# A change to a kernel

A Trainium2 kernel in raw Bass. Each change is traced through the code before it is run; then its result is given, and at the end why.

## The inputs

From the reference program:

~~~python
D_MODEL = 1024
BATCH = 1
SEQ = 256
DEPTH = 1
DEC_BATCH = 8
DEC_SEQ = 1
PAST_LEN = 2048
PAGE_SIZE = 128
MIX_W = D_MODEL
CONV_W = MIX_W // 2
CONV_GROUPS = 4
CONV_K = 3
RET_W = MIX_W // 2
RET_HEADS = 4
RET_HD = RET_W // RET_HEADS
RET_CHUNK = 128
ROPE_BASE = 10000.0
PROJ_W = 3 * CONV_W + 4 * RET_W
N_EXPERTS = 32
TOP_K = 4
D_FF = D_MODEL
SWIGLU_LIMIT = 7.0
SWIGLU_ALPHA = 1.702
EXPERT_BLOCK = 128
RMS_EPS = 1e-6
GN_EPS = 1e-5
kernel_name = "hymba_conv_retention_moe_step"
_drawn_inputs = setup_inputs
def setup_inputs(seed: int = 0) -> dict:
    key = jax.random.key(seed)
    ks = jax.random.split(key, 20)
    f32 = jnp.float32
    nrm = lambda k, s, sc: jax.random.normal(k, s, f32) * sc
    return {
        "x_prompt": nrm(ks[0], (BATCH, SEQ, D_MODEL), 1.0),
        "x_sample": nrm(ks[1], (DEC_BATCH, DEC_SEQ, D_MODEL), 1.0),
        "state_conv": nrm(ks[2], (DEPTH, DEC_BATCH, CONV_K - 1, CONV_W), 1.0),
        "state_ret": nrm(ks[3], (DEPTH, DEC_BATCH, RET_HEADS, RET_HD, RET_HD), 0.5),
        "norm_mix": 1.0 + nrm(ks[4], (DEPTH, D_MODEL), 0.02),
        "w_in": nrm(ks[5], (DEPTH, D_MODEL, PROJ_W), D_MODEL ** -0.5),
        "conv_w": nrm(ks[6], (DEPTH, CONV_K, CONV_W), CONV_K ** -0.5),
        "ret_norm": 1.0 + nrm(ks[7], (DEPTH, RET_W), 0.02),
        "w_out": nrm(ks[8], (DEPTH, MIX_W, D_MODEL), MIX_W ** -0.5),
        "norm_ffn": 1.0 + nrm(ks[9], (DEPTH, D_MODEL), 0.02),
        "w_router": nrm(ks[10], (DEPTH, D_MODEL, N_EXPERTS), D_MODEL ** -0.5),
        "b_router": nrm(ks[11], (DEPTH, N_EXPERTS), 0.01),
        "w_up": nrm(ks[12], (DEPTH, N_EXPERTS, D_MODEL, 2 * D_FF), D_MODEL ** -0.5),
        "b_up": nrm(ks[13], (DEPTH, N_EXPERTS, 2 * D_FF), 0.01),
        "w_down": nrm(ks[14], (DEPTH, N_EXPERTS, D_FF, D_MODEL), D_FF ** -0.5),
        "b_down": nrm(ks[15], (DEPTH, N_EXPERTS, D_MODEL), 0.01),
        "norm_final": 1.0 + nrm(ks[16], (D_MODEL,), 0.02),
    }
def setup_inputs(seed=0):
    import zlib
    import numpy as np
    out = dict(_drawn_inputs(seed))
    spreads = {}
    factors = {'ret_norm': 4.154, 'b_router': 2.799, 'b_up': 8.0, 'b_down': 22.117, 'norm_final': 8.176}
    for name, (base, spread) in spreads.items():
        noise = np.random.default_rng([zlib.crc32(name.encode()), seed]).standard_normal(out[name].shape)
        drawn = base * np.exp(spread * noise) if base else spread * noise
        out[name] = __import__('jax').numpy.asarray(drawn.astype(out[name].dtype))
    for name, factor in factors.items():
        out[name] = (out[name] * factor).astype(out[name].dtype)
    return out
~~~

## The kernel

This version passes the check below. Parts that the changes do not touch are left out, as marked.

~~~python
from contextlib import ExitStack
import concourse.bass as bass
from concourse import mybir
F32 = mybir.dt.float32
BF16 = mybir.dt.bfloat16
I32 = mybir.dt.int32
U32 = mybir.dt.uint32
ALU = mybir.AluOpType
ACT = mybir.ActivationFunctionType
AX = mybir.AxisListType
P = 128
D = 1024
SEQ = 256
NS = 8
T = SEQ + NS
# ... lines 16 to 18 left out
HD = 128
CHUNK = 128
PROJ = 7 * 512
E = 32
TOP = 4
FF = 1024
KT = D // P
# ... lines 26 to 35 left out
FIRST = CPR + 1
# ... lines 37 to 44 left out
def hybrid_layer(nc, x_prompt, x_sample, state_conv, state_ret, norm_mix, w_in, conv_w, ret_norm, w_out,
# ... lines 46 to 54 left out
    with ExitStack() as top:
# ... lines 56 to 59 left out
        def sem(name):
            return top.enter_context(nc.semaphore(name))
# ... lines 62 to 64 left out
        ident = sb("ident", [P, P])
        slots = sb("slots", [P, P])
        minus_half = sb("minus_half", [P, 1])
        x_tok = sb("x_tok", [P, CT, D])
        h_tok = sb("h_tok", [P, CT, D])
        vec = sb("vec", [P, 112])
# ... lines 71 to 80 left out
        tri_b = sb("tri_b", [P, 2, P], BF16)
# ... lines 82 to 85 left out
        bank = top.enter_context(nc.psum_tensor("bank", [P, 8, 512], F32))
        xn1 = shared[:, 0:D]
        xn2, rest2 = h_tok[32:32 + NS, 2, :], h_tok[64:64 + NS, 2, :]
        PIECE2 = (32, 64, 0)
        xn_p = x_tok[:].rearrange("p c d -> p (c d)").bitcast(BF16).rearrange("p (c a d) -> p c a d", c=2, a=3)
# ... lines 91 to 100 left out
        out_done = sem("out_done")
# ... lines 102 to 105 left out
        place = {chunk: s for s, chunk in enumerate(stream)}
# ... lines 107 to 126 left out
        with ExitStack() as ph:
# ... lines 128 to 139 left out
            carved[0] = 2 * FF
# ... lines 141 to 145 left out
            w_rt = lay(6176, KT, E)
            xnt = lay(0, KT, T)
            square = lay(5280, 7, P)
# ... lines 149 to 157 left out
            state = ring_a[:, FIRST - 1, :].rearrange("p (d e) -> p d e", e=HD)
            outer = ring_a[:, FIRST - 2, :].rearrange("p (d e) -> p d e", e=HD)
            sample32 = h_tok[0:HEADS * NS, 0, 0:3 * HD].rearrange("p (a d) -> p a d", a=3)
            k_part = h_tok[:, 1, 0:32]
            q_part = h_tok[:, 1, 32:64]
            v_part = h_tok[:, 1, 64:64 + HD]
            o_part = h_tok[:, 1, 192:192 + HD]
            scores = h_tok[:, 2, :].rearrange("p (c h n) -> p c h n", c=2, h=HEADS)
# ... lines 166 to 171 stand in the diff
            mids = h_tok[:, 1, 320:320 + 2 * HEADS]
            state_mids = h_tok[:, 1, 328:328 + HEADS]
            o_mid = h_tok[:, 1, 332:333]
            diag = h_tok[:, 1, 0:T]
            ones = h_tok[:, 1, 512:512 + P]
# ... lines 177 to 180 left out
            b_rt = lay(6720, E)
            UPPER, MEAN, ONES, DECAY = 0, 1, 2, 3
            HTS, COUNT, BUP = 4, 7, (7, 2)
            PART, LOGIT, RANK = (1, 1, 1), ((0, 0), (1, W), (7, 0)), (4, 4, 5)
            ABOVE, EVERY = 0, 1
            HT0, HT1 = (5, 7), (5, 0, 2)
            C1 = (3, 6)
            stack = lay(6432, E)
            parts = [lay(3808 + 128 * c, TOK[c][1]) for c in range(CT)]
            wo_slot = [ring_b[:, pair, at:at + 2 * FF].rearrange("p (k w) -> p k w", k=4)
                       for pair in (0, 2) for at in (0, 2 * FF)]
            decay = square[:, DECAY:DECAY + HEADS, :]
            x_in = [sem(f"x_in{c}") for c in range(CT)]
            const_in = sem("const_in")
# ... lines 195 to 200 stand in the diff
            g_chain = sem("g_chain")
            ssq_done = sem("ssq_done")
            diag_ready = sem("diag_ready")
            rows_t = sem("rows_t")
# ... lines 205 to 210 stand in the diff
            xt_dve = sem("xt_dve")
            proj_psum = sem("proj_psum")
            proj_out = sem("proj_out")
# ... lines 214 to 258 left out
            tri_ready = sem("tri_ready")
            bu_in = sem("bu_in")
# ... lines 261 to 266 left out
            w_rt_ready = sem("w_rt_ready")
# ... lines 268 to 281 left out
            BU = (64, 96)
# ... lines 283 to 362 left out
            def store_states(sp):
# ... lines 364 to 366 left out
                sp.dma_start(ret_sample[0].rearrange("b h (x d) e -> (b h x) d e", x=4), state).then_inc(state_out, 16)
                sp.wait_ge(ncv_rows, 1)
                sp.dma_start(conv_prompt[0, 0], nc_rows[0:2, :]).then_inc(out_done, 16)
                sp.dma_start(conv_sample[0, :, 1, :], nc_rows[2:2 + NS, :]).then_inc(out_done, 16)
            H, Y, X, HT, C = 0, 2, 3, 4, 6
# ... lines 372 to 389 left out
            def each_overflow(eng, greatest, body, at_round=None, after=None):
                k = eng.alloc_register(f"rounds_{eng.engine.name}")
                eng.reg_mov(k, 0)
                with eng.If(greatest > CAP):
                    with eng.Fori(1, OVER) as r:
                        if at_round is not None:
                            at_round(r)
                        with eng.Fori(0, E) as e:
                            count = eng.value_load(counts[0:1, bass.ds(e, 1)], min_val=0, max_val=T)
                            with eng.If(count > r * CAP):
# ... lines 400 to 405 left out
            def _(sp):
                sp.dma_start(x_tok[:, 0, :], x_prompt[0, 0:P]).then_inc(x_in[0], 16)
                sp.dma_start(x_tok[:, 1, :], x_prompt[0, P:SEQ]).then_inc(x_in[1], 16)
# ... lines 409 to 412 left out
                sp.dma_start(rows[24:88, :], state_conv[0].rearrange("b j (m p) -> (b j m) p", p=P)).then_inc(rows_in, 16)
# ... lines 414 to 416 left out
                sp.dma_start(square[:], c_square[:, 1:8, :]).then_inc(const_in, 16)
                sp.dma_start(rope[:], c_rope).then_inc(const_in, 16)
                sp.dma_start(xi[:], c_xi[:, 0:HEADS, :]).then_inc(const_in, 16)
                sp.dma_start(zeta[:], c_xi[:, HEADS, 0:HEADS]).then_inc(const_in, 16)
# ... lines 421 to 432 stand in the diff
                        sp.dma_start(w_ring[:, j % 2], mix_src(j)).then_inc(win[j % 2], 16)
                    else:
                        i = j - 2 * len(ORDER)
# ... lines 436 to 441 stand in the diff
                            sp.wait_ge(summed, 5)
                        elif j == 15:
# ... lines 444 to 454 stand in the diff
                                 hs_part[32 * g:32 * g + NS, :].rearrange("p (n t) -> p n t", n=2)).then_inc(hs_in, 16)
                def fill(s, at, done):
                    sp.dma_start(ring(s)[:, at], chunk_src(stream[s])[:, at]).then_inc(done, 16)
                sp.wait_ge(wo_psum, 3)
                fill(FIRST, slice(0, 4 * FF), landed[FIRST])
                sp.wait_ge(wo_psum, 4)
                fill(FIRST + 2, slice(0, 2 * FF), half_in[0])
                sp.wait_ge(wo_psum, 6)
                fill(FIRST + 2, slice(2 * FF, 4 * FF), landed[FIRST + 2])
                sp.wait_ge(third, 1)
                fill(FIRST + 1, slice(0, 4 * FF), landed[FIRST + 1])
                sp.wait_ge(state1_out, 16)
                for s in range(RING, LAST):
                    if s < RING + HALVES:
                        sp.wait_ge(half_used, s - RING + 1)
                        fill(s, slice(0, 2 * FF), half_in[s - RING + 1])
                        sp.wait_ge(mm_done, s - RING + 1)
                        fill(s, slice(2 * FF, 4 * FF), landed[s % RING])
# ... lines 473 to 481 left out
                    if s >= LAST - 2:
                        for c in range(2):
                            sp.dma_start(ring(s)[:, c * 2 * FF:(c + 1) * 2 * FF].rearrange("p (k n) -> p k n", k=4),
# ... lines 485 to 488 left out
                sp.dma_start(g_fin[:], norm_final.rearrange("(a d) -> a d", a=1)
                             .partition_broadcast(P)[:, 0, :]).then_inc(late_in, 16)
# ... lines 491 to 495 left out
                for c in range(2):
                    sp.wait_ge(fin_ready, c + 1)
                    sp.wait_ge(fin_rows, c + 1)
                    sp.dma_start(y_prompt[0, c * P:(c + 1) * P, :], h_tok[:, c, :]).then_inc(stored, 16)
                sp.wait_ge(fin_ready, 3)
                sp.wait_ge(fin_rows, 3)
                sp.dma_start(y_sample.rearrange("b s d -> (b s) d"), h_tok[0:NS, 2, :]).then_inc(stored, 16)
                sp.wait_ge(stored, 48)
                sp.wait_ge(out_done, 16 * 3)
            @block.gpsimd
            def _(pool):
                pool.memset(minus_half[:], -0.5).then_inc(g_chain, 1)
                chain = [1]
                def root(out, in_, eps, n):
                    chain[0] += 1
                    pool.tensor_scalar(out, in_, eps, None, ALU.add).then_inc(g_chain, 1)
                    pool.wait_ge(g_chain, chain[0])
                    return pool.tensor_tensor(out, out, minus_half[0:n].broadcast_to(list(out.shape)), ALU.pow)
                def scale(summed, at):
                    for i, c in enumerate(FIRST_IN):
# ... lines 516 to 521 left out
                def summed_squares(out, a, b):
                    chain[0] += 1
                    pool.tensor_tensor(small[:, out:out + 1], small[:, a:a + 1], small[:, b:b + 1], ALU.add).then_inc(g_chain, 1)
# ... lines 525 to 533 left out
                pool.tensor_scalar(small[:, 7:8], small[:, 7:8], RMS_EPS, None, ALU.add).then_inc(g_chain, 1)
# ... lines 535 to 539 left out
                for c in range(CT):
                    pool.wait_ge(comb_added, CT * (E - 1) + c + 1)
                    n = TOK[c][1]
                    pool.tensor_tensor(weighted[c], h_tok[0:n, c, 0:512], g_fin[0:n, 0:512],
                                       ALU.mult).then_inc(fin_weighted, 1)
                def last_root(c0, c1, i):
                    pool.wait_ge(fin_ssq, c1)
                    pool.tensor_tensor(st[:, 6 + c0:6 + c1], st[:, c0:c1], st[:, 3 + c0:3 + c1], ALU.add).then_inc(fin_chain, 1)
# ... lines 548 to 550 left out
                pool.wait_ge(fin_eps, 1)
                last_root(0, 1, 0)
                last_root(1, CT, 1)
            @block.tensor
# ... lines 555 to 560 stand in the diff
                for i, c in enumerate(FIRST_IN):
                    n = TOK[c][1]
                    pe.wait_ge(x_in[c], 16)
                    for half in range(2):
# ... lines 565 to 570 stand in the diff
                        slot = i // 2 % 2
                        if i == 0:
                            pe.wait_ge(win_half, 16)
                        elif m % 2 == 0:
# ... lines 575 to 593 left out
                def run(j):
                    for _ in project(j):
# ... lines 596 to 601 left out
                for _ in range(3):
# ... lines 603 to 611 left out
                pe.wait_ge(const_in, 16 * 5)
# ... lines 613 to 711 left out
                def part_logits(c, ks):
                    n = TOK[c][1]
                    at = P if c == 2 else 0
                    for k in ks:
                        g = k % 4
                        mm = pe.matmul(bank[g * E:(g + 1) * E, PART[c], at:at + n], w_rt[:, k, :], h_t[c][:, k, 0:n],
# ... lines 718 to 720 left out
                def logits(c):
                    n = TOK[c][1]
                    b, at = LOGIT[c]
                    mm = pe.matmul(bank[0:n, b, at:at + E], parts[c], stack, start=True, stop=(c != 1))
                    if c != 1:
                        mm.then_inc(lg_psum, 1)
                def whole_logits(ks):
                    b, at = LOGIT[1]
                    for k in ks:
                        mm = pe.matmul(bank[:, b, at:at + E], h_t[1][:, k, :], w_rt[:, k, :], start=False, stop=(k == KT - 1))
                    if KT - 1 in ks:
                        mm.then_inc(lg_psum, 1)
                def turn_bias(js):
                    for j in js:
                        mm = pe.transpose(bank[:, BUP[j // 4], j % 4 * 2 * E:(j % 4 + 1) * 2 * E],
                                          x_tok[BU[0]:P, 2, j:j + KT * P - KT + 1:KT], ident[BU[0]:P, BU[0]:P])
                    return mm
                def rank(c, which, of, start, stop):
                    return pe.matmul(bank[:, RANK[c], 0:E], tri_b[:, which, :],
# ... lines 740 to 752 left out
                pe.wait_ge(w_rt_ready, 2)
# ... lines 754 to 760 left out
                for k in range(KT):
                    mm = turn(bank[:, HTS, k * NS:(k + 1) * NS], h_tok[0:NS, 2, k * P:(k + 1) * P], NS)
# ... lines 763 to 772 left out
                pe.wait_ge(tri_ready, 1)
                rank(0, ABOVE, 0, True, True).then_inc(rank_psum, 1)
# ... lines 775 to 789 left out
                rank(2, ABOVE, 2, True, False)
                rank(2, EVERY, 0, False, True).then_inc(rank_psum, 1)
                def keep_clock(count):
                    for _ in range(count):
                        pe.matmul(bank[:, BUP[0], W:2 * W], xn_p[:, 0, 0, 0:P], xn_p[:, 0, 0, 0:W], start=True, stop=True)
                def gather_first(parts, halves, start, stop):
                    for p in halves:
                        for i, (marks, rows) in enumerate(parts):
                            for half in range(2):
                                at = half * 512 + p * W
                                mm = pe.matmul(bank[half * CAP:(half + 1) * CAP, C1[p], 0:W], marks, rows[:, at:at + W],
# ... lines 801 to 807 stand in the diff
                pe.wait_ge(third, 1)
                gather_first([(pick_b[:, 0, :], xn_p[:, 0, a, :]) for a in range(3)], range(2), True, False)
                rank(1, EVERY, 0, True, False)
                rank(1, EVERY, 2, False, False)
# ... lines 812 to 817 stand in the diff
                keep_clock(1)
                pe.wait_ge(pick_in, 3)
                pe.wait_ge(xn_ready, 3)
                gather_first([(pick[:, 0, :], xn1)], (0,), False, True).then_inc(first_half, 1)
                gather_first([(pick[:, 0, :], xn1)], (1,), False, True).then_inc(xg_psum, 1)
                def count_marks():
                    for i, c in enumerate((0, 2, 1)):
                        mm = pe.matmul(bank[:, COUNT, W:W + E], tri_b[:, EVERY, :], mask[:, c, :], start=(i == 0), stop=(i == CT - 1))
                    mm.then_inc(rank_psum, 1)
                def turn_first(p):
                    for j in (2 * p, 2 * p + 1):
# ... lines 829 to 834 stand in the diff
                turn_bias(range(0, 4))
                def gather(n):
                    pe.wait_ge(pick_ready, n)
                    if not isinstance(n, int):
# ... lines 839 to 848 left out
                    for i, (marks, rows) in enumerate(parts):
                        for half in range(2):
                            mm = pe.matmul(bank[half * CAP:(half + 1) * CAP, X, :], marks, rows[:, half * 512:(half + 1) * 512],
                                           start=(i == 0), stop=(i == len(parts) - 1))
                    mm.then_inc(xg_psum, 1)
                def turn_x(n):
                    pe.wait_ge(xg_copied, n + 1)
                    for j in range(4):
                        mm = pe.transpose(bank[:, X, j * P:(j + 1) * P], xg[:, j:j + 4 * P - 3:4], ident[:])
                    mm.then_inc(xt_psum, 1)
                def turn_marks(n, gathered):
# ... lines 860 to 863 left out
                    for c, (t0, m) in enumerate(TOK):
                        mm = pe.transpose(bank[:, X, t0:t0 + m], gated_pick[0:m, c, :], ident[0:m, 0:m])
                    mm.then_inc(spread_psum, 1)
                def up(n, j, src):
                    x = xs[:, n % 2 if isinstance(n, int) else 0, j, :]
                    for b in range(2):
                        for half in range(2):
                            mm = pe.matmul(bank[half * CAP:(half + 1) * CAP, up_bank(n) + b, :].rearrange("q (k p) -> q p k", k=KT), x,
                                           src[:, half * FF + b * 512:half * FF + (b + 1) * 512],
                                           start=(j == 0), stop=(j == KT - 1))
                    return mm
                def turn_h(n):
# ... lines 876 to 878 left out
                    for j in range(KT):
                        mm = pe.transpose(bank[:, HT + j // 4, j % 4 * P:(j % 4 + 1) * P], h_rows[:, j * P:(j + 1) * P],
                                          ident[:])
# ... lines 882 to 889 left out
                def part(s, j):
                    return ring(s)[:, j % 2 * 2 * FF:(j % 2 + 1) * 2 * FF]
# ... lines 892 to 962 left out
                def await_half(s, half):
# ... lines 964 to 966 left out
                    if half == halved and s - 1 not in pairs:
                        r, count = signal[s]
                        pe.wait_ge(landed[r], count)
# ... lines 970 to 1030 left out
                def downs_last():
                    pe.wait_ge(act_ready, E)
                    for p in range(2):
                        s = place["d", E - 1, p]
                        r, count = signal[s]
                        pe.wait_ge(landed[r], count)
# ... lines 1037 to 1076 left out
            def _(act):
                act.dma_start(ident[:], c_square[:, 0, :]).then_inc(ident_in, 16)
                act.dma_start(rows[0:8, :], norm_mix.rearrange("a (k p) -> (a k) p", p=P)).then_inc(norm_in, 16)
                act.dma_start(x_tok[0:NS, 2, :], x_sample.rearrange("b s d -> (b s) d")).then_inc(x_in[2], 16)
# ... lines 1081 to 1098 left out
                nc.scalar.activation(vec[:, 8:96], bank[:, 7, 8:96], ACT.Copy).then_inc(vec_ready, 1)
# ... lines 1100 to 1109 left out
                for b in range(4):
                    act.wait_ge(kv_tok_psum, b + 1)
                    for h in range(HEADS):
                        dst = k_tok[:, b, h, :] if b < 2 else v_tok[:, (b - 2) * HEADS + h, :]
                        ins = nc.scalar.activation(dst, bank[:, 4 + b, h * HD:(h + 1) * HD], ACT.Copy,
                                                   scale=zeta[:, h:h + 1] if b < 2 else 1.0)
                    ins.then_inc(kv_tok, 1)
# ... lines 1117 to 1188 left out
                act.wait_ge(out_done, 16 * 3)
# ... lines 1190 to 1209 left out
                def gather_out(n):
# ... lines 1211 to 1213 left out
                    nc.scalar.activation(xg[:], bank[:, X, :], ACT.Copy).then_inc(xg_copied, 1)
# ... lines 1215 to 1244 left out
                def square_part(p, c, done):
                    n = TOK[c][1]
                    nc.scalar.activation(sig[0:n].rearrange("p j s -> p (j s)"), h_tok[0:n, c, p * 512:(p + 1) * 512],
# ... lines 1248 to 1299 left out
                for c in range(CT):
# ... lines 1301 to 1303 left out
                    nc.scalar.activation(h_tok[0:n, c, 0:512], weighted[c], ACT.Copy,
                                         scale=st[0:n, 6 + c:7 + c]).then_inc(fin_rows, 1)
            @block.vector
            def _(dve):
                chain = [0]
                def link(ins):
                    chain[0] += 1
# ... lines 1311 to 1316 stand in the diff
                nc.vector.memset(ones, 1.0).then_inc(eps_ready, 1)
                dve.wait_ge(norm_turned, 1)
                nc.vector.tensor_copy(vec[:, 0:8], bank[:, 2, 0:8]).then_inc(norm_turned, 1)
                def weigh_norm(out, in_, k0, k1, n, count):
                    dve.wait_ge(xt_psum1, count)
                    tt(out, in_, vec[:, k0:k1].rearrange("p (k a) -> p k a", a=1).broadcast_to([P, k1 - k0, n]),
                       ALU.mult).then_inc(xt_dve, 1)
# ... lines 1324 to 1330 left out
                dve.wait_ge(ident_in, 16)
                for i, c in enumerate(FIRST_IN):
                    t0, n = TOK[c]
                    dve.wait_ge(scale_ready, i + 1)
                    ts(diag[0:n, t0:t0 + n], ident[0:n, 0:n], small[0:n, 3 + c:4 + c], None, ALU.mult).then_inc(diag_ready, 1)
                dve.wait_ge(rstd_spread, 2)
                dve.wait_ge(xt_dve, 5)
                tt(xnt[:], x_raw[:], rstd_row.rearrange("p (a t) -> p a t", a=1).broadcast_to([P, KT, T]),
                   ALU.mult).then_inc(xt_dve, 1)
                for m in range(4):
                    dve.wait_ge(proj_psum, m + 1)
# ... lines 1342 to 1356 stand in the diff
                    tt(tmp[0:64], t[64:128], sin[64:128], ALU.mult).then_inc(v_chain, 1)
                    link(tt(tmp[64:128], t[0:64], sin[0:64], ALU.mult))
                    link(tt(t[:, :, :], t[:, :, :], cos, ALU.mult))
                    if scaled:
                        link(tt(t[:, :, :], t[:, :, :], tmp[:, :, :], ALU.add))
                        ts(t[:, :, :], t[:, :, :], HD ** -0.5, None, ALU.mult).then_inc(rotated, 1)
                        dve.wait_ge(rotated, 1)
                    else:
                        tt(t[:, :, :], t[:, :, :], tmp[:, :, :], ALU.add).then_inc(rotated, 1)
# ... lines 1366 to 1371 left out
                rotate(qr, False)
                tt(q_xi, qr[:, :, CHUNK:2 * CHUNK], xi[:], ALU.mult).then_inc(rotated, 1)
                link(nc.vector.memset(u_pad[:, :, 0:2], 0.0))
                dve.wait_ge(proj_out, 12)
# ... lines 1376 to 1381 stand in the diff
                    stt(out=out, in0=total.rearrange("p (g a) -> p g a", a=1).broadcast_to([P, n, HD]), scalar=-1.0 / HD,
                        in1=in_, op0=ALU.mult, op1=ALU.add).then_inc(done, 1)
                dve.wait_ge(kv_tok, 4)
                less_mean(v_mid, v_tok, mids, 2 * HEADS, v_mid_ready)
                every = [P, HD // 4, HD]
                dve.wait_ge(parts_in, 48)
                link(tt(outer, k_part.rearrange("p (d a) -> p d a", a=1).broadcast_to(every),
                        v_part.rearrange("p (a e) -> p a e", a=1).broadcast_to(every), ALU.mult))
                dve.wait_ge(state_in, 16)
                stt(out=state, in0=state, scalar=route[:, E + CT + HEADS * NS:E + CT + HEADS * NS + 1], in1=outer,
                    op0=ALU.mult, op1=ALU.add).then_inc(snew, 1)
                dve.wait_ge(snew, 1)
                link(tt(outer, state, q_part.rearrange("p (d a) -> p d a", a=1).broadcast_to(every), ALU.mult))
                for c in range(2):
                    dve.wait_ge(sc_psum, c + 1)
                    tt(scores[:, c], bank[:, 6 + c, :].rearrange("p (h n) -> p h n", h=HEADS), decay,
                       ALU.mult).then_inc(sc_ready, 1)
                for i, d in enumerate((16, 8, 4, 2, 1)):
                    if i:
                        dve.wait_ge(summed, i)
                    tt(outer[:, 0:d] if d > 1 else o_part.rearrange("p (a e) -> p a e", a=1), outer[:, 0:d],
                       outer[:, d:2 * d], ALU.add).then_inc(summed, 1)
# ... lines 1404 to 1406 left out
                for m in range(4):
                    dve.wait_ge(proj_out, 16)
                    dve.wait_ge(proj_psum, 16 + m + 1)
                    tt(u_pad[:, m, 2:SEQ + 2], mix_in[:, m, 0:SEQ], bank[:, m, 0:SEQ], ALU.mult).then_inc(v_chain, 1)
                    tt(u_s[:, m, :], mix_in[:, m, SEQ:T], bank[:, m, SEQ:T], ALU.mult).then_inc(xc_used, 1)
# ... lines 1412 to 1422 left out
                for h in range(HEADS):
                    ins = stt(out=state1[:, h, :], in0=state1[:, h, :], scalar=float(gammas[h][1]),
                              in1=bank[:, 7, h * P:(h + 1) * P], op0=ALU.mult, op1=ALU.add)
                ins.then_inc(s2_ready, 1)
                cw = lambda j, m: vec[:, 12 + j * 4 + m:13 + j * 4 + m]
                past = vec[:, 24:88].rearrange("p (b j m) -> p j m b", b=NS, j=2)
                def tap(j):
                    for m in range(4):
                        if j == 0:
                            ts(mix_in[:, m, 0:SEQ], u_pad[:, m, 0:SEQ], cw(0, m), None, ALU.mult).then_inc(v_chain, 1)
                            ts(mix_in[:, m, SEQ:T], past[:, 0, m, :], cw(0, m), None, ALU.mult).then_inc(v_chain, 1)
                            continue
                        stt(out=mix_in[:, m, 0:SEQ], in0=u_pad[:, m, j:j + SEQ], scalar=cw(j, m),
                            in1=mix_in[:, m, 0:SEQ], op0=ALU.mult, op1=ALU.add).then_inc(v_chain, 1)
                        src = past[:, 1, m, :] if j == 1 else u_s[:, m, :]
                        stt(out=mix_in[:, m, SEQ:T], in0=src, scalar=cw(j, m), in1=mix_in[:, m, SEQ:T],
                            op0=ALU.mult, op1=ALU.add).then_inc(v_chain, 1)
# ... lines 1440 to 1447 left out
                for h in range(HEADS):
                    tt(vt[:, h, :], tmp[:, h, :], tmp[:, h, :], ALU.mult).then_inc(dev_ready, 1)
                dve.wait_ge(proj_out, 20)
                for h in range(HEADS):
                    ts(sg[:, h, :], sg[:, h, :], vec[:, 8 + h:9 + h], None, ALU.mult).then_inc(v_chain, 1)
                chain[0] += HEADS
                dve.wait_ge(v_chain, chain[0])
                def gate_conv(m):
                    dve.wait_ge(proj_psum, 24 + m + 1)
                    tt(mix_in[:, m, :], mix_in[:, m, :], bank[:, m, 0:T], ALU.mult).then_inc(gated, 1)
                dve.wait_ge(dev_ready, HEADS)
                link(tt(tmp[:, :, :], tmp[:, :, :], sg[:, :, :], ALU.mult))
                gate_conv(0)
                for h in range(HEADS):
                    dve.wait_ge(std_ready, h + 1)
                    link(nc.vector.reciprocal(vt[:, h, :], vt[:, h, :]))
                    tt(mix_in[:, 4 + h, :], tmp[:, h, :], vt[:, h, :], ALU.mult).then_inc(mix_ready, 1)
# ... lines 1465 to 1468 left out
                def add_rows(c, b, count, at, done):
                    dve.wait_ge(wo_psum, count)
                    tt(h_tok[:, c, at], bank[:, b, 0:at.stop - at.start], x_tok[:, c, at], ALU.add).then_inc(done, 1)
                def keep_parts(c, count):
                    n, col = TOK[c][1], P if c == 2 else 0
                    dve.wait_ge(part_lg, count)
                    nc.vector.tensor_copy(parts[c], bank[:, PART[c], col:col + n]).then_inc(part_lg, 1)
                top = top8[:, :, 0:TOP]
                iota = route[:, 0:E]
                def choose(i, c):
                    n = TOK[c][1]
# ... lines 1480 to 1485 stand in the diff
                    link(nc.vector.max_index(idx8[:, c, :], top8[:, c, :], logit[:, c, :]))
                    link(tt(onehot[:, c], iota.rearrange("p (a e) -> p a e", a=1).broadcast_to([P, TOP, E]),
                            idx8[:, c, 0:TOP].rearrange("p (k a) -> p k a", a=1).broadcast_to([P, TOP, E]), ALU.is_equal))
                    ins = nc.vector.tensor_reduce(mask[:, c, :], onehot[:, c].rearrange("p k e -> p e k"), AX.X, ALU.max)
                    if c == 2:
                        link(ins)
                        ins = tt(mask[:, c, :], mask[:, c, :], route[:, E + c:E + c + 1].broadcast_to([P, E]), ALU.mult)
                    ins.then_inc(mask_ready, 1)
                    tt(gate[:, c, :], top[:, c, :], top8[:, c, 0:1].broadcast_to([P, TOP]), ALU.subtract).then_inc(top_ready, 1)
                def place_tokens(i, c):
                    dve.wait_ge(mask_ready, i + 1)
                    dve.wait_ge(rank_psum, i + 1)
                    link(stt(out=rankm[:, c, :], in0=bank[:, RANK[c], 0:E], scalar=1.0,
                             in1=mask[:, c, :], op0=ALU.add, op1=ALU.mult))
                    if c == 2:
                        for a in (32, 64):
                            ins = nc.vector.tensor_copy(rankm[a:a + NS, 2, :], rankm[0:NS, 2, :])
                        link(ins)
# ... lines 1504 to 1516 left out
                tt(h_tok[0:NS, 2, :], h_tok[0:NS, 2, :], x_tok[0:NS, 2, :], ALU.add).then_inc(h2_ready, 1)
# ... lines 1518 to 1536 left out
                def gate_tables():
                    dve.wait_ge(exp_ready, CT)
                    link(nc.vector.tensor_reduce(gsum, gate, AX.X, ALU.add))
                    link(nc.vector.reciprocal(gsum, gsum))
                    link(tt(gate, gate, gsum.rearrange("p (c a) -> p c a", a=1).broadcast_to([P, CT, TOP]), ALU.mult))
                    link(tt(prod.rearrange("p c k e -> p (c k) e"), onehot.rearrange("p c k e -> p (c k) e"),
                            gate.rearrange("p c (k a) -> p (c k) a", a=1).broadcast_to(each), ALU.mult))
                    nc.vector.tensor_reduce(gates[:], prod.rearrange("p c k e -> p c e k"), AX.X, ALU.add).then_inc(gates_ready, 1)
                def loads():
                    dve.wait_ge(rank_psum, CT + 1)
                    link(nc.vector.tensor_copy(counts[:], bank[:, COUNT, W:W + E]))
                    nc.vector.tensor_reduce(most[:], counts[:], AX.X, ALU.max).then_inc(counted, 1)
# ... lines 1549 to 1554 left out
                def mark_gates(n, e):
# ... lines 1556 to 1560 left out
                    tt(gated_pick[:], gated_pick[:], gates[:, :, e].broadcast_to([P, CT, P]),
                       ALU.mult).then_inc(marks_gated, 1)
                def x_out(n):
# ... lines 1564 to 1566 left out
                    tt(xs[:, n % 2 if isinstance(n, int) else 0].rearrange("p (h j) s -> p j h s", h=2),
                       bank[:, X, :].rearrange("p (j h s) -> p j h s", j=4, h=2),
                       vec[:, 104:112].rearrange("p (h j a) -> p j h a", h=2, a=1).broadcast_to([P, 4, 2, CAP]),
                       ALU.mult).then_inc(xs_ready, 1)
                def bias_clamp(n, e):
# ... lines 1572 to 1576 left out
                    tt(hb[:].rearrange("p h j s -> p j h s"),
                       bank[:, HT:HT + 2, :].rearrange("p a (j h s) -> p (a j) h s", h=2, s=CAP),
                       bias_up[:, e, :, :].rearrange("p a h j -> p j h a").broadcast_to([P, KT, 2, CAP]),
                       ALU.add).then_inc(biased, 1)
                    dve.wait_ge(biased, n + 1)
                    ts(hb[:, 0], hb[:, 0], LIMIT, None, ALU.min).then_inc(clamped, 1)
                    ts(hb[:, 1], hb[:, 1], LIMIT, -LIMIT, ALU.min, ALU.max).then_inc(lin_ready, 1)
                def activate(n, used, out=av):
                    dve.wait_ge(clamped, n + 1)
                    dve.wait_ge(lin_ready, n + 1)
                    stt(out=hb[:, 1], in0=hb[:, 1], scalar=1.0, in1=hb[:, 0],
                        op0=ALU.add, op1=ALU.mult).then_inc(lin_used, 1)
# ... lines 1589 to 1592 left out
                    tt(out[:], sig[:], hb[:, 1], ALU.mult).then_inc(act_ready, 1)
                def add(q, c, b=C):
# ... lines 1595 to 1600 left out
                    if c == 2 and isinstance(q, int) and q < CT * FOLD:
                        tt(sums, sums, bank[:, b:b + 2, 0:P], ALU.add).then_inc(comb_added, 1)
                        return
                    rows = h_tok[0:m, c, :].rearrange("p (a b) -> p a b", a=2)
                    tt(rows, rows, bank[0:m, b:b + 2, :], ALU.add).then_inc(comb_added, 1)
                def add_bias(c):
# ... lines 1607 to 1610 left out
                    tt(rows, rows, bank[0:m, C:C + 2, :], ALU.add).then_inc(bias_added, 1)
# ... lines 1612 to 1658 left out
                def add_last(p, c):
# ... lines 1660 to 1665 left out
                    tt(rows, rows, bank[0:m, b:b + 2, 0:256], ALU.add).then_inc(comb_added, 1)
# ... lines 1667 to 1671 left out
                for c in range(CT):
                    add_last(1, c)
                    if c == 1:
                        dve.wait_ge(fin_part, CT)
                        ts(st[:, 0:CT], st[:, 0:CT], RMS_EPS, None, ALU.add).then_inc(fin_eps, 1)
                def next_ranks(r):
                    ts(rankm[:], rankm[:], -float(CAP), None, ALU.add).then_inc(ranks_moved, 1)
# ... lines 1679 to 1689 left out
                def weigh_again(k):
                    dve.wait_ge(comb_added, k * CT + SUMS)
                    dve.wait_ge(fin_weighted, CT)
                    for c in range(CT):
                        ins = weigh(c)
                    ins.then_inc(weighed_again, 1)
                    dve.wait_ge(weighed_again, 1)
                    dve.wait_ge(fin_redone, CT)
                    ts(st[:, 0:CT], st[:, 0:CT], RMS_EPS, None, ALU.add).then_inc(weighed_again, 1)
                each_overflow(dve, greatest, overflow, next_ranks, weigh_again)
                for c, (t0, n) in enumerate(TOK):
                    dve.wait_ge(fin_scale, min(c, 1) + 1)
                    stt(out=h_tok[0:n, c, 512:D], in0=h_tok[0:n, c, 512:D], scalar=st[0:n, 6 + c:7 + c],
                        in1=g_fin[0:n, 512:D], op0=ALU.mult, op1=ALU.mult).then_inc(fin_ready, 1)
# ... lines 1704 to 1719 left out
    half = HD // 2
# ... lines 1721 to 1758 left out
~~~

## The check

Each version is built for the chip and then run in the instruction-level simulator with its race detector on. The run must end, and the outputs must be finite and agree with the reference within bounds. A version can fail by a data race, a semaphore race, a deadlock, NaN or inf, wrong values, a read of memory that it has not written, or a refusal by the build. The simulator fills memory that was never written with NaN and refuses most reads of bytes that still belong to an earlier tile. The race detector takes semaphore waits and drains, with what follows from them, as order. Queue order serves between TensorE's matmuls and transposes, except in the row-tile case below; on another engine it does not order a compute instruction's write after an earlier compute instruction's read, whatever the distance. It also counts as data races, when nothing orders them, two engines on one PSUM bank and 32-partition quadrant, reads included; two matmuls from different row tiles of one tiling mode into one bank and quadrant; and two Pool instructions in which different Q7 cores both read or both write the same 16 partitions, the cores being counted from each operand's start partition. A wait on an engine's compute instruction covers its earlier compute instructions. Most reads of SBUF or PSUM bytes last written under another tensor's name are refused, padding included.

## Change 1, to the kernel above

~~~diff
--- before.py
+++ after.py
@@ -166,6 +166,7 @@
             q_xi = h_tok[:, 0, 512:1024].rearrange("p (h n) -> p h n", h=HEADS)
             state1 = h_tok[:, 1, 512:1024].rearrange("p (h n) -> p h n", h=HEADS)
             x_raw = mix_in
+            filled = h_tok[:, 2, 512:640].bitcast(BF16)
             rstd_row = h_tok[:, 0, 0:T]
             v_mid = lay(4224, 2 * HEADS, HD)
             state1_mid = h_tok[:, 0, 0:512].rearrange("p (h n) -> p h n", h=HEADS)
@@ -195,6 +196,7 @@
             ident_in = sem("ident_in")
             rows_in = sem("rows_in")
             misc_in = sem("misc_in")
+            b_rt_in = sem("b_rt_in")
             state_in = sem("state_in")
             win = [sem(f"win{s}") for s in range(2)]
             v_chain = sem("v_chain")
@@ -205,6 +207,7 @@
             vec_ready = sem("vec_ready")
             norm_in = sem("norm_in")
             norm_turned = sem("norm_turned")
+            fill_ready = sem("fill_ready")
             xt_psum1 = sem("xt_psum1")
             win_half = sem("win_half")
             rstd_spread = sem("rstd_spread")
@@ -421,12 +424,6 @@
                 sp.dma_start(route[:], c_route).then_inc(const_in, 16)
                 sp.dma_start(w_ring[:, 1], mix_src(1)).then_inc(win[1], 16)
                 sp.dma_start(slots[:], c_slots).then_inc(slots_in, 16)
-                sp.dma_start(state, state_ret[0].rearrange("b h (x d) e -> (b h x) d e", x=4)).then_inc(state_in, 16)
-                sp.dma_start(w_rt[:], w_router[0].rearrange("(k p) e -> p k e", p=P)).then_inc(misc_in, 16)
-                sp.dma_start(b_rt[:], b_router.partition_broadcast(P)[:, 0, :]).then_inc(misc_in, 16)
-                for half, p0 in enumerate(BU):
-                    sp.dma_start(x_tok[p0:p0 + E, 2, :], b_up[0, :, half * FF:(half + 1) * FF]).then_inc(bu_in, 16)
-                sp.dma_start(conv_sample[0, :, 0, :], state_conv[0, :, 1, :]).then_inc(out_done, 16)
                 for j in range(2, 2 * len(ORDER) + 4):
                     if j < 2 * len(ORDER):
                         sp.wait_ge(proj_psum, 2 * (j - 1))
@@ -436,6 +433,8 @@
                         if i >= 2:
                             sp.wait_ge(proj_psum, 2 * (2 * len(ORDER) - 3 + i))
                         sp.dma_start(wo_slot[i], out_src(i)).then_inc(wo_in[i], 16)
+                    if j == 2:
+                        sp.dma_start(state, state_ret[0].rearrange("b h (x d) e -> (b h x) d e", x=4)).then_inc(state_in, 16)
                     if j >= 3:
                         k = (j - 3) // 2
                         if j == 13:
@@ -444,11 +443,17 @@
                             store_states(sp)
                         if j % 2 and k < FIRST - 1:
                             sp.dma_start(ring_a[:, k, :], chunk_src(stream[k])).then_inc(landed[k], 16)
+                        if j == 3:
+                            sp.dma_start(w_rt[:], w_router[0].rearrange("(k p) e -> p k e", p=P)).then_inc(misc_in, 16)
+                            for half, p0 in enumerate(BU):
+                                sp.dma_start(x_tok[p0:p0 + E, 2, :], b_up[0, :, half * FF:(half + 1) * FF]).then_inc(bu_in, 16)
+                            sp.dma_start(conv_sample[0, :, 0, :], state_conv[0, :, 1, :]).then_inc(out_done, 16)
                         if j == 17:
                             sp.wait_ge(state_out, 16)
                             sp.dma_start(ring_a[:, FIRST - 1, :], chunk_src(stream[FIRST - 1])).then_inc(landed[FIRST - 1], 16)
                             sp.wait_ge(o_psum, 2)
                             sp.dma_start(b_down_sb, b_down[0]).then_inc(late_in, 16)
+                sp.dma_start(b_rt[:], b_router.partition_broadcast(P)[:, 0, :]).then_inc(b_rt_in, 16)
                 sp.wait_ge(hs_copied, 4)
                 for g in range(4):
                     sp.dma_start(h_tok[0:NS, 2, :].rearrange("p (n g t) -> p g n t", n=2, g=4)[:, g],
@@ -555,6 +560,11 @@
             def _(pe):
                 def turn(out, in_, n):
                     return pe.transpose(out, in_, ident[0:n, 0:n])
+                def keep_warm(count):
+                    for _ in range(count):
+                        pe.matmul(bank[:, 1, 0:2 * P], filled[:, 0:P], filled, start=True, stop=True)
+                pe.wait_ge(fill_ready, 1)
+                keep_warm(17)
                 pe.wait_ge(ident_in, 16)
                 pe.wait_ge(norm_in, 16)
                 turn(bank[:, 2, 0:8], rows[0:8, :], 8).then_inc(norm_turned, 1)
@@ -565,6 +575,9 @@
                         for k in range(4 * half, 4 * half + 4):
                             mm = turn(XT[c][half][:, k % 4, 0:n], x_tok[0:n, c, k * P:(k + 1) * P], n)
                         mm.then_inc(xt_psum1, 1)
+                        if c < 2:
+                            keep_warm(1)
+                keep_warm(2)
                 def project(j):
                     for m in range(4):
                         i = 4 * j + m
@@ -801,7 +814,7 @@
                                                start=(start and i == 0), stop=(stop and i == len(parts) - 1))
                     return mm
                 pe.wait_ge(first_piece, 1)
-                keep_clock(2)
+                keep_clock(5)
                 pe.wait_ge(ht_dve, 1)
                 whole_logits((6, 7))
                 pe.wait_ge(pick_in, 1)
@@ -812,6 +825,7 @@
                 pe.wait_ge(pick_in, 2)
                 pe.wait_ge(xn_ready, 2)
                 gather_first([(pick[32:32 + NS, 1, :], xn2)], (0,), False, False)
+                keep_clock(2)
                 pe.wait_ge(mask_ready, 3)
                 rank(1, ABOVE, 1, False, True).then_inc(rank_psum, 1)
                 gather_first([(pick[32:32 + NS, 1, :], xn2)], (1,), False, False)
@@ -829,6 +843,7 @@
                         at = j // 2 * 2 * P + j % 2
                         mm = pe.transpose(bank[:, C1[p], j % 2 * P:(j % 2 + 1) * P], xg[:, at:at + 2 * P - 1:2], ident[:])
                     return mm
+                keep_clock(2)
                 pe.wait_ge(first_half, 2)
                 turn_first(0).then_inc(first_half, 1)
                 pe.wait_ge(bu_in, 32)
@@ -1311,6 +1326,7 @@
                     ins.then_inc(v_chain, 1)
                     dve.wait_ge(v_chain, chain[0])
                 tt, ts, stt = nc.vector.tensor_tensor, nc.vector.tensor_scalar, nc.vector.scalar_tensor_tensor
+                nc.vector.memset(filled, 1.0).then_inc(fill_ready, 1)
                 nc.vector.memset(small[:, 6:14], 0.0).then_inc(eps_ready, 1)
                 nc.vector.memset(small[:, 14:15], GN_EPS).then_inc(eps_ready, 1)
                 nc.vector.memset(diag[:, SEQ:T], 0.0).then_inc(eps_ready, 1)
@@ -1342,15 +1358,6 @@
                     tt(kr[:, m, :], bank[:, m, 0:T], rstd_row, ALU.mult).then_inc(proj_out, 1)
                 dve.wait_ge(const_in, 16 * 5)
                 dve.wait_ge(vec_ready, 1)
-                dve.wait_ge(misc_in, 32)
-                for k in range(KT):
-                    ins = ts(w_rt[:, k, :], w_rt[:, k, :], vec[:, 88 + k:89 + k], None, ALU.mult)
-                ins.then_inc(w_rt_ready, 1)
-                dve.wait_ge(ident_in, 16)
-                dve.wait_ge(const_in, 16 * 5)
-                nc.vector.tensor_copy(tri_b[:, ABOVE, :], square[:, UPPER, :])
-                nc.vector.tensor_copy(tri_b[:, EVERY, :], square[:, ONES, :]).then_inc(tri_ready, 1)
-                nc.vector.tensor_reduce(stack, ident[:].rearrange("p (g e) -> p e g", e=E), AX.X, ALU.add).then_inc(w_rt_ready, 1)
                 def rotate(t, scaled):
                     cos = rope[:, 0:1, :].broadcast_to([P, HEADS, T])
                     sin = rope[:, 1:2, :].broadcast_to([P, HEADS, T])
@@ -1376,6 +1383,15 @@
                 for a, src in enumerate((kr, qr, vt)):
                     nc.vector.tensor_copy(packed[:, a, :].rearrange("p (b h) -> p h b", h=HEADS),
                                           src[:, :, SEQ:T]).then_inc(s_packed, 1)
+                dve.wait_ge(misc_in, 16)
+                for k in range(KT):
+                    ins = ts(w_rt[:, k, :], w_rt[:, k, :], vec[:, 88 + k:89 + k], None, ALU.mult)
+                ins.then_inc(w_rt_ready, 1)
+                dve.wait_ge(ident_in, 16)
+                dve.wait_ge(const_in, 16 * 5)
+                nc.vector.tensor_copy(tri_b[:, ABOVE, :], square[:, UPPER, :])
+                nc.vector.tensor_copy(tri_b[:, EVERY, :], square[:, ONES, :]).then_inc(tri_ready, 1)
+                nc.vector.tensor_reduce(stack, ident[:].rearrange("p (g e) -> p e g", e=E), AX.X, ALU.add).then_inc(w_rt_ready, 1)
                 def less_mean(out, in_, total, n, done):
                     nc.vector.tensor_reduce(total, in_, AX.X, ALU.add).then_inc(done, 1)
                     dve.wait_ge(done, 1)
@@ -1480,6 +1496,8 @@
                     dve.wait_ge(lg_psum, i + 1)
                     dve.wait_ge(scale_ready, CT + i + 1)
                     b, col = LOGIT[c]
+                    if i == 0:
+                        dve.wait_ge(b_rt_in, 16)
                     link(stt(out=logit[0:n, c, :], in0=bank[0:n, b, col:col + E],
                              scalar=small[0:n, 9 + c:10 + c], in1=b_rt[0:n, :], op0=ALU.mult, op1=ALU.add))
                     link(nc.vector.max(top8[:, c, :], logit[:, c, :]))
~~~

### Trace

1. Hunks in order.
   - `filled` is named: `h_tok[:, 2, 512:640]` as bf16.
   - Semaphores `b_rt_in` and `fill_ready` are added.
   - On SP, the early loads of `state`, `w_rt`, `b_rt`, `b_up` and `conv_sample` are removed. `state` goes to j == 2; `w_rt`, `b_up` and `conv_sample` go to j == 3; `b_rt` goes after the loop on `b_rt_in`.
   - On TensorE, `keep_warm` writes bank 1, columns 0:256: 17 times at the start, once per half for c < 2, then twice.
   - `keep_clock(2)` becomes 5, and two further `keep_clock(2)` calls appear, all on bank 7.
   - VectorE gets the memset of `filled`. The block for `w_rt`, `tri_b` and `stack` moves behind the `packed` copies and waits `misc_in` 16 instead of 32. `choose` waits `b_rt_in` at i == 0.

2. Shape of `filled`. 128 fp32 columns give 256 bf16 columns. The stationary operand `filled[:, 0:P]` is [128, 128], the moving one is [128, 256], and the output `bank[:, 1, 0:2 * P]` is 256 fp32, 1 KiB of one bank. Both operands are bf16 in SBUF. The memset covers all 128 partitions and all 256 columns.

3. Is `filled` written before it is read? `nc.vector.memset(filled, 1.0).then_inc(fill_ready, 1)` is the first VectorE work, and `pe.wait_ge(fill_ready, 1)` stands before `keep_warm(17)`. The bytes are read as a view of `h_tok`, the tensor that was written, so the name is the same.

4. Can a later writer of `h_tok[:, 2, 512:640]` meet the last `keep_warm` read? The printed overlapping writer is `scores`, by VectorE after `dve.wait_ge(sc_psum, c + 1)`. That increment comes from score matmuls queued behind `project`, hence behind `keep_warm(2)`; matmuls complete in program order. The sample stores and `hs_part` DMA come later still. Scratch for the first sums of squares stands in left-out lines.

5. Does bank 1 hold anything at that time? The printed early uses are bank 2 (`norm_turned`) and bank 7 (`vec`). `XT[c][half]` is defined in left-out lines, as is the place of the spread rstd. A collision would need one of those in bank 1 while `weigh_norm` or ScalarE reads it; no printed line shows that. The next printed use is projection m = 1, read as `bank[:, m, 0:T]` after `proj_psum` 2. Its matmuls start behind `keep_warm(2)` on the same engine, so the dummy product is out of the way before that read is released.

6. SP at the first trips. j = 2 waits `proj_psum` 2, loads `w_ring[:, 0]`, then `state`. j = 3 waits `proj_psum` 4, loads `w_ring[:, 1]`, then ring slot 0, `w_rt`, both halves of `b_up` and `conv_sample`. Do those proj values depend on the moved loads? They need x, the norms and `win`; slots 0 and 1 are loaded before the loop. No cycle there.

7. Middle trip, j = 13: k = 5, and SP waits `summed` 5. VectorE must reach the sums, passing `misc_in` 16 (j = 3) and `state_in` 16 (j = 2). Both were issued ten trips earlier. Slot `FIRST - 1`, which holds `state`, is refilled only at j = 17 after `state_out` 16, so the delayed load into it meets no refill.

8. Last trip, j = 17: i = 3, `proj_psum` 2 * (11 + 3) = 28, then `state_out` 16 and `o_psum` 2, then the `b_rt` load. Could `choose` hold back something SP needs? Its logits need the output projection, which itself needs `wo_in[3]` from this trip. The waits before the `b_rt` load concern earlier retention work and 28 projection results. VectorE reaches `b_rt_in` only after those, so no cycle forms in the printed lines.

9. Counts. `misc_in` now gets one DMA, and its printed waiter asks for 16. `b_rt_in` gets one DMA and 16 is awaited, covering later `choose` calls on the same queue. `out_done` still receives three increments and is awaited at 48. `bu_in` keeps two DMAs against 32. Each single-DMA semaphore is awaited at its full count, so no partial completion satisfies a wait.

10. Do the delayed landings cover live bytes? `w_rt` is 6176..6432, `stack` 6432..6464, `b_rt` 6720..6752, beyond `square` (5280..6176) and `v_mid` (4224..5248). `w_rt` and `b_rt` were already live from the start until routing, and `stack` is only written later than before, so their occupation only becomes shorter. `b_up` goes to partitions 64..127 of x_tok chunk 2, away from sample rows 0..7.

11. The waits removed with the VectorE block: `misc_in` 32, and repeats of `ident_in` and `const_in`. The `const_in` 80 and `vec_ready` waits stay before `rotate`, so `rope` and `vec[:, 88:96]` are covered; `const_in` gets square, rope, xi, zeta and route, five. The block adds no `v_chain` increments, so `link` counts hold. TensorE waits `w_rt_ready` 2 and `tri_ready` 1 only at the logits and ranks, past the scores and output projection, which VectorE reaches after this block.

12. `keep_clock` writes bank 7, columns W:2W; `at = half * 512 + p * W` with two pieces gives W = 256. Does it meet a reader? `LOGIT[2]` is bank 7, columns 0:32. `rank(2, ABOVE, 2, ...)` uses mask 2, whose chain begins with the logit read, and that rank stands before the first `keep_clock`. Its guarding wait is in left-out lines, but the old call had the same need, and raising 2 to 5 adds no new access.

13. Could the new calls erase counts? `count_marks` writes bank 7 at W:W+E, but only its definition precedes the last new `keep_clock(2)`; between that call and `turn_bias(range(0, 4))` the printed text has no call of it. `turn_bias` writes columns 0:256 of bank 7 afterwards. So no VectorE or ScalarE read of bank 7 is pending. Open groups lie in banks 3, 6 and 5, so `start=True` in bank 7 clears none of their `has_written` bits; the PSUM page of the Trainium skill limits the clear to the written bank and quadrants.

14. The operand of `keep_clock` is `xn_p[:, 0, 0, 0:256]`, x_tok bytes of chunk 0, written before `first_piece`. The last new call reads it after `xg_psum` is signalled. Would anyone released by that signal overwrite x_tok? The printed copies on that path go from the bank to `xg`; a full list of x_tok writers is not printed.

15. Weighing. Waits, counts and moved loads close. The riskiest access is `keep_warm` into bank 1 among the unseen `XT` places; for the later projection it is closed by queue order before `proj_psum`. The second is the late `xn_p` read. No printed line yields a fault, so the forecast is that the version will pass.

Verdict before the run: it passes the check (chance of passing: 84 in 100).

### Result

The version passed the check. It also gave the right result on a Trainium2 chip.

## Why change 1 passed

A near version deadlocked:

~~~text
DeadlockException: Deadlock detected!
simulate(): machine quiescent with 37 timeline(s) still parked — deadlock:
  core 0 I-482: parked on SemWait { wait: SyncWait { sync_type: semaphore, id: 185, ant_name: Some("ssq2"), wait_mode: sem_ge_imm, wait_value: Some(2), wait_reg: None }, receive_overhead_ns: 35 }
  core 0 I-4919: parked on SemWait { wait: SyncWait { sync_type: semaphore, id: 147, ant_name: Some("s_tok_psum"), wait_mode: sem_ge_imm, wait_value: Some(1), wait_reg: None }, receive_overhead_ns: 8 }
[cut]
~~~

From that version to this one:

~~~diff
--- before.py
+++ after.py
@@ -197,4 +197,5 @@
             rows_in = sem("rows_in")
             misc_in = sem("misc_in")
+            b_rt_in = sem("b_rt_in")
             state_in = sem("state_in")
             win = [sem(f"win{s}") for s in range(2)]
@@ -453,5 +454,5 @@
                             sp.wait_ge(o_psum, 2)
                             sp.dma_start(b_down_sb, b_down[0]).then_inc(late_in, 16)
-                sp.dma_start(b_rt[:], b_router.partition_broadcast(P)[:, 0, :]).then_inc(misc_in, 16)
+                sp.dma_start(b_rt[:], b_router.partition_broadcast(P)[:, 0, :]).then_inc(b_rt_in, 16)
                 sp.wait_ge(hs_copied, 4)
                 for g in range(4):
@@ -1358,13 +1359,4 @@
                 dve.wait_ge(const_in, 16 * 5)
                 dve.wait_ge(vec_ready, 1)
-                dve.wait_ge(misc_in, 32)
-                for k in range(KT):
-                    ins = ts(w_rt[:, k, :], w_rt[:, k, :], vec[:, 88 + k:89 + k], None, ALU.mult)
-                ins.then_inc(w_rt_ready, 1)
-                dve.wait_ge(ident_in, 16)
-                dve.wait_ge(const_in, 16 * 5)
-                nc.vector.tensor_copy(tri_b[:, ABOVE, :], square[:, UPPER, :])
-                nc.vector.tensor_copy(tri_b[:, EVERY, :], square[:, ONES, :]).then_inc(tri_ready, 1)
-                nc.vector.tensor_reduce(stack, ident[:].rearrange("p (g e) -> p e g", e=E), AX.X, ALU.add).then_inc(w_rt_ready, 1)
                 def rotate(t, scaled):
                     cos = rope[:, 0:1, :].broadcast_to([P, HEADS, T])
@@ -1392,4 +1384,13 @@
                     nc.vector.tensor_copy(packed[:, a, :].rearrange("p (b h) -> p h b", h=HEADS),
                                           src[:, :, SEQ:T]).then_inc(s_packed, 1)
+                dve.wait_ge(misc_in, 16)
+                for k in range(KT):
+                    ins = ts(w_rt[:, k, :], w_rt[:, k, :], vec[:, 88 + k:89 + k], None, ALU.mult)
+                ins.then_inc(w_rt_ready, 1)
+                dve.wait_ge(ident_in, 16)
+                dve.wait_ge(const_in, 16 * 5)
+                nc.vector.tensor_copy(tri_b[:, ABOVE, :], square[:, UPPER, :])
+                nc.vector.tensor_copy(tri_b[:, EVERY, :], square[:, ONES, :]).then_inc(tri_ready, 1)
+                nc.vector.tensor_reduce(stack, ident[:].rearrange("p (g e) -> p e g", e=E), AX.X, ALU.add).then_inc(w_rt_ready, 1)
                 def less_mean(out, in_, total, n, done):
                     nc.vector.tensor_reduce(total, in_, AX.X, ALU.add).then_inc(done, 1)
@@ -1496,4 +1497,6 @@
                     dve.wait_ge(scale_ready, CT + i + 1)
                     b, col = LOGIT[c]
+                    if i == 0:
+                        dve.wait_ge(b_rt_in, 16)
                     link(stt(out=logit[0:n, c, :], in0=bank[0:n, b, col:col + E],
                              scalar=small[0:n, 9 + c:10 + c], in1=b_rt[0:n, :], op0=ALU.mult, op1=ALU.add))
~~~

The easiest place to break was the late `b_rt` load. In the near version it incremented `misc_in` after SP's loop, while VectorE met `dve.wait_ge(misc_in, 32)` before `rotate`. Only the `w_rt` load, at j == 3, had given its 16. SP could not leave the loop: at j == 13 it waits `summed` 5, which VectorE gives well after `rotate`, and at j == 17 it waits `state_out` 16 and `o_psum` 2. So VectorE waited for a load that stood behind VectorE's own later work. That cycle comes from the code.

The message prints a quiescent machine with parked waits on `ssq2` and `s_tok_psum`. They are likely victims downstream. The `misc_in` pair is not in the printed part.

In the passing version `dve.wait_ge(misc_in, 16)` needs only the `w_rt` load, issued at j == 3 behind `proj_psum` 4. `b_rt` has its own `b_rt_in`, awaited in `choose` just before its first read, and by then SP no longer needs VectorE to leave the loop. The change before `rotate` from 32 to no wait also lets the packing run first; whether 16 at the old place would suffice was not run. The run on the chip gave the right result too.

The trace in hindsight. The forecast was right. Steps 6 to 9 decided it: the j == 3 load, the work SP still awaits, and `b_rt_in` awaited only in `choose`.

Step 13 is false in "Open groups lie in banks 3, 6 and 5". `rank(1, ...)` uses `RANK[1]` = 4, bank 5's group closed earlier, and bank 1's `whole_logits` is still open at `keep_clock(5)`. None is bank 7, so the conclusion stands.

Step 7 is false in "issued ten trips earlier" for `state`: 13 - 2 = 11; ten fits `w_rt`.

Steps 4, 5, 12 and 14 rested partly on left-out lines (early scratch, `XT` places, the guard on bank 7, `x_tok` writers). Step 6 took slot 0's first load from left-out lines. The pass settles these doubts for the checked run.

To carry over. When a load moves behind a loop on its issuing queue, list each wait on its semaphore whose count needs that load, and check that no wait inside the loop needs work queued after such a wait; a split semaphore lets early readers wait only for the loads they use.
